# A change to a kernel

A Trainium2 kernel in Tile for eight cores. Each change is traced through the code before it is run; then its result is given, and at the end why.

## The inputs

From the reference program:

~~~python
D_MODEL = 1024
BATCH = 1
SEQ = 512
DEPTH = 1
GM_WIDTH = D_MODEL // 2
GM_GROUPS = 8
GM_CHUNK = 128
DIL_PAIRS = ((128, 1), (512, 4), (2048, 16))
N_DIL = len(DIL_PAIRS)
HEADS_PER_GROUP = 8
HEAD_DIM = 64
ATT_WIDTH = HEADS_PER_GROUP * HEAD_DIM
N_ATT_HEADS = N_DIL * HEADS_PER_GROUP
ATT_BLOCK = 128
NEG_INF = -1e30
REL_BUCKETS = 32
REL_MAX_EXACT = 16
REL_MAX_DIST = 2048
N_EXPERTS = 32
TOP_K = 4
D_EXPERT = D_MODEL
SWIGLU_LIMIT = 7.0
SWIGLU_ALPHA = 1.702
MOE_BLOCK = 128
DN_ALPHA = (2 * DEPTH) ** 0.25
DN_BETA = (8 * DEPTH) ** -0.25
LN_EPS = 1e-5
UV_COLS = 2 * GM_WIDTH
QKV_COLS = N_DIL * 3 * ATT_WIDTH
GATE_COLS = 2 * D_MODEL
IN_COLS = UV_COLS + QKV_COLS + GATE_COLS
kernel_name = "hybrid_gmlp_dilated_attn_moe_deepnorm"
_first_inputs = setup_float32
_narrow_inputs = setup_float32
~~~

The reference program's inputs, by name, type and shape, before any split over the cores:

~~~text
x: bfloat16 [1, 512, 1024]
c: bfloat16 [1, 1024]
w_ada: bfloat16 [1, 1024, 6144]
b_ada: bfloat16 [1, 6144]
w_in: bfloat16 [1, 1024, 7680]
gm_ln_g: bfloat16 [1, 512]
gm_ln_b: bfloat16 [1, 512]
gm_w_s: bfloat16 [1, 8, 128, 128]
gm_b_s: bfloat16 [1, 8, 128]
w_branch_a: bfloat16 [1, 512, 1024]
w_branch_b: bfloat16 [1, 512, 1024]
w_out: bfloat16 [1, 1024, 1024]
rel_bias: bfloat16 [32, 24]
ln1_g: bfloat16 [1, 1024]
ln1_b: bfloat16 [1, 1024]
w_router: bfloat16 [1, 1024, 32]
b_router: bfloat16 [1, 32]
w_gate: bfloat16 [1, 32, 1024, 1024]
b_gate: bfloat16 [1, 32, 1024]
w_up: bfloat16 [1, 32, 1024, 1024]
b_up: bfloat16 [1, 32, 1024]
w_down: bfloat16 [1, 32, 1024, 1024]
b_down: bfloat16 [1, 32, 1024]
ln2_g: bfloat16 [1, 1024]
ln2_b: bfloat16 [1, 1024]
~~~

## The kernel

This version passes the check below. Lines that stand in the diff are not repeated here, as marked.

~~~python
import math
import numpy as np
import ml_dtypes
import concourse.bass as bass
from concourse import mybir
BF = mybir.dt.bfloat16
F32 = mybir.dt.float32
AF = mybir.ActivationFunctionType
OP = mybir.AluOpType
AX = mybir.AxisListType
ALPHA = 2.0 ** 0.25
EPS = 1e-5
GROUPS = [list(range(8))]
ALL8 = ("core_a", "core_b", "hbm")
GRP = ("core_a", "core_b")
def input_shard_spec():
    return {
        "w_ada": (None, None, ALL8),
        "b_ada": (None, ALL8),
        "gm_ln_g": (None, ALL8),
        "gm_ln_b": (None, ALL8),
        "gm_w_s": (None, ALL8, None, None),
        "gm_b_s": (None, ALL8, None),
        "w_gate": (None, GRP, None, "hbm"),
        "w_up": (None, GRP, None, "hbm"),
        "w_down": (None, GRP, "hbm", None),
        "b_gate": (None, GRP, "hbm"),
        "b_up": (None, GRP, "hbm"),
    }
def _bucket(d):
    d = np.asarray(d)
    df = np.float32(d)
    large = 16 + (np.log(np.maximum(df, np.float32(16.0)) / np.float32(16.0)) / np.float32(math.log(128.0)) * np.float32(16.0))
    large = np.minimum(large.astype(np.int32), 31)
    return np.where(d < 16, d, large)
def _bias_onehots():
    def build(dist, valid):
        oh = np.zeros((33, len(dist)), np.float32)
        b = _bucket(np.maximum(dist, 0))
        for i in range(len(dist)):
            if valid[i]:
                oh[b[i], i] = 1.0
            else:
                oh[32, i] = 1.0
        return oh
    d0 = 511 - np.arange(1023)
    v0 = build(d0, (d0 >= 0) & (d0 <= 128))
    d1 = 127 - np.arange(255)
    v1 = build(d1 * 4, d1 >= 0)
    v2 = build(d1 * 4, (d1 >= 0) & (d1 % 4 == 0))
    pad = np.zeros((33, 1), np.float32)
    return np.concatenate([v0, pad, v1, pad, v2, pad], axis=1)
def kernel(tc, ins, outs):
    nc = tc.nc
    PE, DVE, ACT, POOL, SP = nc.tensor, nc.vector, nc.scalar, nc.gpsimd, nc.sync
    pid = nc.partition_id()
    eye = np.eye(128, dtype=np.float32)
    tril = np.tril(np.ones((128, 128), np.float32))
    cst = np.concatenate([eye, tril.T, np.ones((128, 128), np.float32), eye[::-1]], axis=1).astype(ml_dtypes.bfloat16)
    c_bf = nc.inline_tensor(cst, name="cst_bf")
    pair = np.zeros((128, 128), np.float32)
    for a in range(128):
        pair[a, a] = 0.5
        pair[a, a ^ 64] = 0.5
    c_f32 = nc.inline_tensor(np.concatenate([eye, pair], axis=1), name="cst_f32")
    c_oh = nc.inline_tensor(_bias_onehots().astype(ml_dtypes.bfloat16), name="cst_oh")
    vec_d = nc.dram_tensor("vec_d", [1536], BF)
    mod_d = nc.dram_tensor("mod_d", [48, 128], BF)
    w_d = nc.dram_tensor("w_d", [512, 32], F32)
# ... lines 70 to 84 stand in the diff
        SP.dma_start(out=c_row[:], in_=ins["c"][0].rearrange("(k p) -> k p", p=128))
        ACT.dma_start(out=cb[:], in_=c_bf[:, :])
        cf = pool.tile([128, 256], F32, name="cf")
        ACT.dma_start(out=cf[:], in_=c_f32[:, :])
# ... lines 89 to 101 stand in the diff
            src = w_in[0, k * 128:k * 128 + 128, 0:5632].rearrange("p (j c) -> p j c", c=512)[:, :, bass.ds(pid * 64, 64)]
            SP.dma_start(out=win[:, k, :, :], in_=src)
        for k in range(8):
            src = w_in[0, k * 128:k * 128 + 128, 5632:7680].rearrange("p (j c) -> p j c", c=1024)[:, :, bass.ds(pid * 128, 128)]
            SP.dma_start(out=wga[:, k, :, :], in_=src)
        tab = p1.tile([33, 3], BF, name="tab")
        DVE.memset(tab[32:33, :], -1e30)
        POOL.dma_start(out=tab[0:32, :], in_=ins["rel_bias"].rearrange("b (g h) -> b g h", h=8)[:, :, bass.ds(pid, 1)].rearrange("b g h -> b (g h)"), allow_slow_non_contiguous=True)
        oh = p1.tile([33, 1536], BF, name="oh")
        ACT.dma_start(out=oh[:], in_=c_oh[:, :])
        ws_n = p1.tile([128, 128], BF, name="ws_n")
        ACT.dma_start(out=ws_n[:], in_=ins["gm_w_s"][0, 0])
        bs_row = p1.tile([1, 128], BF, name="bs_row")
        ACT.dma_start(out=bs_row[:], in_=ins["gm_b_s"][0])
        gmg = p1.tile([128, 64], BF, name="gmg")
# ... lines 117 to 127 stand in the diff
                SP.dma_start(out=xo[h * 64 + t * 16:h * 64 + t * 16 + 16, :], in_=ins["x"][0, bass.ds(pid * 16 + t * 128, 16), h * 512:h * 512 + 512])
        lnv = pool.tile([128, 4, 512], BF, name="lnv")
        for i, nm in enumerate(("ln1_g", "ln1_b", "ln2_g", "ln2_b")):
            for h in range(2):
                SP.dma_start(out=lnv[h * 64:h * 64 + 64, i, :], in_=ins[nm][0, h * 512:h * 512 + 512].partition_broadcast(64))
        wrt = p1.tile([128, 8, 32], BF, name="wrt")
        SP.dma_start(out=wrt[:], in_=ins["w_router"][0].rearrange("(k p) e -> p k e", p=128))
        brt = p1.tile([1, 32], BF, name="brt")
        SP.dma_start(out=brt[:], in_=ins["b_router"][:, :])
        bdn = pool.tile([32, 1024], BF, name="bdn")
        SP.dma_start(out=bdn[:], in_=ins["b_down"][0])
        bgu_r = pool.tile([64, 128], BF, name="bgu_r")
        SP.dma_start(out=bgu_r[0:32, :], in_=ins["b_gate"][0].rearrange("e (m p) -> (e m) p", p=128))
        SP.dma_start(out=bgu_r[32:64, :], in_=ins["b_up"][0].rearrange("e (m p) -> (e m) p", p=128))
        cps = ps.tile([128, 8], BF, name="cps", tag="m0")
        PE.transpose(cps[:], c_row[:], ident[0:8, 0:8])
        cth = p1.tile([128, 8], F32, name="cth")
        csl = p1.tile([128, 8], BF, name="csl")
        ACT.activation(cth[:], cps[:], AF.Tanh, scale=0.5)
        DVE.scalar_tensor_tensor(cth[:], cth[:], 1.0, cps[:], OP.add, OP.mult)
        DVE.tensor_scalar(csl[:], cth[:], 0.5, None, OP.mult)
        mps = ps.tile([128, 6], F32, name="mps", tag="m1")
        PE.matmul(mps[:], lhsT=b_row[:], rhs=ident[0:6, 0:6], start=True, stop=False, skip_group_check=True)
        for k in range(8):
            for j in range(6):
                PE.matmul(mps[:, j:j + 1], lhsT=wada[:, k, j * 128:j * 128 + 128], rhs=csl[:, k:k + 1], start=False, stop=(k == 7 and j == 5), skip_group_check=True)
        mine = p1.tile([128, 6], F32, name="mine")
        DVE.tensor_copy(mine[:], mps[:])
        modT = pool.tile([128, 8, 6], F32, name="modT")
        with tc.collective(replica_groups=GROUPS, shared_outs=[modT[:]], sems=1) as cc:
            (s,) = cc.sems
            cc.remote_dma_broadcast_einops(modT[:], mine[:], remote_sem=s, repeat="R p f -> S p R f")
            cc.wait_inc(s, 16, acquire=[modT[:]])
        mt = modT[:].rearrange("p r f -> p (r f)")
        sc1 = p1.tile([128, 8], F32, name="sc1")
        DVE.tensor_scalar(sc1[:], mt[:, 8:16], 1.0, None, OP.add)
        mrp = ps.tile([48, 128], F32, name="mrp", tag="m0")
        PE.matmul(mrp[:], lhsT=mt, rhs=identf, start=True, stop=True)
        mrow = p1.tile([48, 128], BF, name="mrow")
        DVE.tensor_copy(mrow[:], mrp[:])
        SP.dma_start(out=mod_d[:, :], in_=mrow[:])
        modv = pool.tile([128, 4, 512], BF, name="modv")
# ... lines 170 to 175 stand in the diff
            PE.matmul(vp[:, 0:n], lhsT=tab[:, g:g + 1], rhs=oh[:, o:o + n], start=True, stop=True)
            DVE.tensor_copy(vrow[:, o:o + n], vp[:, 0:n])
        SP.dma_start(out=vec_d[:].unsqueeze(0), in_=vrow[:])
        B0 = p1.tile([128, 4, 512], BF, name="B0")
        B12 = p1.tile([128, 2, 128], BF, name="B12")
        va = vec_d[:]
# ... lines 182 to 188 stand in the diff
                DVE.bn_stats(stt[:, h, :], x[:, t, h * 512:h * 512 + 512])
            mv = p1.tile([128, 2], F32, name="mv", tag="mv", bufs=2)
# ... lines 191 to 201 stand in the diff
            else:
                ACT.activation(hT[:, k, :], src, AF.Identity, bias=mt[:, k:k + 1], scale=sc1[:, k:k + 1])
        def perm(ap):
            return ap.rearrange("p (l r) -> p r l", r=4)
        vgp = ps.tile([128, 4, 64], F32, name="vgp", tag="mm", bufs=2)
        for t in range(4):
            for k in range(8):
                PE.matmul(vgp[:, t, :], lhsT=hT[:, k, t * 128:t * 128 + 128], rhs=win[:, k, 1, :], start=(k == 0), stop=(k == 7))
        vg = p1.tile([128, 4, 64], F32, name="vg")
        ACT.activation(vg[:], vgp[:], AF.Gelu_apprx_tanh)
        vst = p1.tile([128, 4, 2], F32, name="vst")
        for t in range(4):
            st6 = p1.tile([128, 6], F32, name="st6", tag="st6", bufs=2)
            DVE.bn_stats(st6[:], vg[:, t, :])
            DVE.bn_aggr(vst[:, t, :], st6[:])
        vsa = p1.tile([128, 8, 8], F32, name="vsa")
        with tc.collective(replica_groups=GROUPS, shared_outs=[vsa[:]], sems=1) as cc:
            (s,) = cc.sems
            cc.remote_dma_broadcast_einops(vsa[:], vst[:].rearrange("p a b -> p (a b)"), remote_sem=s, repeat="R p f -> S p R f")
            cc.wait_inc(s, 16, acquire=[vsa[:]])
        up = ps.tile([64, 512], F32, name="up", tag="mm", bufs=2)
        for k in range(8):
            PE.matmul(up[:], lhsT=win[:, k, 0, :], rhs=hT[:, k, :], start=(k == 0), stop=(k == 7))
        uT = p1.tile([64, 512], BF, name="uT")
        ACT.activation(uT[:], up[:], AF.Gelu_apprx_tanh)
        gsend = p1.tile([128, 2, 512], BF, name="gsend")
        for a in range(2):
# ... lines 229 to 235 stand in the diff
        with tc.collective(replica_groups=GROUPS, shared_outs=[grecv[:]], sems=1) as cc:
# ... lines 237 to 244 stand in the diff
                PE.matmul(qp[:], lhsT=win[:, k, 2 + 3 * g:4 + 3 * g, :].rearrange("p a b -> p (a b)"), rhs=hT[:, k, :], start=(k == 0), stop=(k == 7))
            ACT.activation(qT[:, g, :].rearrange("p (r l) -> p r l", r=4), perm(qp[0:64, :]), AF.Copy, scale=0.125)
            if g == 0:
                DVE.tensor_copy(kT[:, g, :], qp[64:128, :])
            else:
                DVE.tensor_copy(kT[:, g, :].rearrange("p (r l) -> p r l", r=4), perm(qp[64:128, :]))
        V = p1.tile([128, 3, 4, 64], BF, name="V")
        for g in range(3):
            vp_ = ps.tile([128, 4, 64], F32, name="vp_", tag="mm", bufs=2)
            for t in range(4):
                for k in range(8):
# ... lines 256 to 264 stand in the diff
            for g in (1, 2):
                PE.matmul(S[:, 384 + 128 * g:512 + 128 * g], lhsT=qT[:, g, r * 128:r * 128 + 128], rhs=kT[:, g, r * 128:r * 128 + 128], start=False, stop=True, skip_group_check=True)
            nm = p1.tile([128, 1], F32, name="nm", tag="nm", bufs=2)
            DVE.reduce_max(nm[:], S[:, 0:768], axis=AX.X, negate=True)
            P = p1.tile([128, 6, 128], BF, name="P", tag="P", bufs=2)
            den = p1.tile([128, 1], F32, name="den", tag="den", bufs=2)
            ACT.activation(P[:].rearrange("p a b -> p (a b)"), S[:, 0:768], AF.Exp, bias=nm[:], accum_out=den[:])
            rd = p1.tile([128, 1], F32, name="rd", tag="rd", bufs=2)
            DVE.reciprocal(rd[:], den[:])
            PTp = ps.tile([128, 6, 128], BF, name="PTp", tag="tp", bufs=2)
            for j in range(6):
                PE.transpose(PTp[:, j, :], P[:, j, :], ident)
            PT = p1.tile([128, 6, 128], BF, name="PT", tag="PT", bufs=2)
            DVE.tensor_copy(PT[:, 0:3], PTp[:, 0:3])
            ACT.copy(PT[:, 3:6], PTp[:, 3:6])
            Op = ps.tile([128, 64], F32, name="Op", tag="m1")
            for j in range(6):
                rhs = V[:, 0, j, :] if j < 4 else V[:, j - 3, r, :]
                PE.matmul(Op[:], lhsT=PT[:, j, :], rhs=rhs, start=(j == 0), stop=(j == 5))
            Os = p1.tile([128, 64], BF, name="Os", tag="Os", bufs=2)
            DVE.tensor_scalar(Os[:], Op[:], rd[:], None, OP.mult)
            OTp = ps.tile([64, 128], BF, name="OTp", tag="m0")
            PE.transpose(OTp[:], Os[:], ident)
            ACT.copy(ysend[64:128].rearrange("p s (t q r) -> p t s q r", t=4, r=4)[:, :, :, :, r], OTp[:].rearrange("p (t s q) -> p t s q", t=4, s=8))
        mu = p1.tile([128, 8], F32, name="mu")
        sq = p1.tile([128, 8, 4], F32, name="sq")
        vs4 = vsa[:].rearrange("p r (t b) -> p r t b", b=2)
        DVE.tensor_tensor(sq[:], vs4[:, :, :, 0], vs4[:, :, :, 0], OP.mult)
        DVE.tensor_tensor(sq[:], sq[:], vs4[:, :, :, 1], OP.add)
        ex2 = p1.tile([128, 4], F32, name="ex2")
        DVE.reduce_sum(mu[:, 0:4], vs4[:, :, :, 0].rearrange("p r t -> p t r"), axis=AX.X)
        DVE.reduce_sum(ex2[:], sq[:].rearrange("p r t -> p t r"), axis=AX.X)
        DVE.tensor_scalar(mu[:, 0:4], mu[:, 0:4], 0.125, None, OP.mult)
        DVE.tensor_tensor(mu[:, 4:8], mu[:, 0:4], mu[:, 0:4], OP.mult)
        DVE.scalar_tensor_tensor(ex2[:], ex2[:], 0.125, mu[:, 4:8], OP.mult, OP.subtract)
        rstd(ex2[:], ex2[:])
        vn = p1.tile([128, 4, 64], F32, name="vn")
        vln = p1.tile([128, 4, 64], BF, name="vln")
        for t in range(4):
            DVE.tensor_scalar(vn[:, t, :], vg[:, t, :], mu[:, t:t + 1], ex2[:, t:t + 1], OP.subtract, OP.mult)
        DVE.tensor_tensor(vn[:], vn[:], gmg[:].unsqueeze(1).broadcast_to([128, 4, 64]), OP.mult)
        DVE.tensor_tensor(vln[:], vn[:], gmb[:].unsqueeze(1).broadcast_to([128, 4, 64]), OP.add)
        wsp = ps.tile([128, 128], BF, name="wsp", tag="m0")
        PE.transpose(wsp[:], ws_n[:], ident)
        wsT = p1.tile([128, 128], BF, name="wsT")
        DVE.tensor_tensor(wsT[:], wsp[:], triu, OP.mult)
        sp_ = ps.tile([64, 4, 128], F32, name="sp_", tag="mm", bufs=2)
        for t in range(4):
            PE.matmul(sp_[:, t, :], lhsT=ones[0:1, 0:64], rhs=bs_row[:], start=True, stop=False)
            PE.matmul(sp_[:, t, :], lhsT=vln[:, t, :], rhs=wsT[:], start=False, stop=True)
        DVE.tensor_tensor(ysend[0:64].rearrange("p s (t q) -> p t s q", t=4), sp_[:].rearrange("p t (s q) -> p t s q", s=8), uT[:].rearrange("p (t s q) -> p t s q", t=4, s=8), OP.mult)
        yrecv = p1.tile([128, 8, 64], BF, name="yrecv")
        with tc.collective(replica_groups=GROUPS, shared_outs=[yrecv[:]], sems=1) as cc:
            (s,) = cc.sems
            cc.remote_dma_broadcast_einops(yrecv[:], ysend[:], remote_sem=s, rearrange="R p S c -> S p R c")
            cc.wait_inc(s, 16, acquire=[yrecv[:]])
        Ap = ps.tile([128, 8, 64], F32, name="Ap", tag="mm", bufs=2)
        Bp = ps.tile([128, 8, 64], F32, name="Bp", tag="mm", bufs=2)
        for ct in range(8):
# ... lines 324 to 331 stand in the diff
        DVE.tensor_tensor(mT[:], m1[:], m2[:], OP.add)
        mix = ps.tile([128, 512], F32, name="mix", tag="mm", bufs=2)
        for ct in range(8):
            for h in range(2):
                PE.matmul(mix[h * 64:h * 64 + 64, :], lhsT=mT[:, ct, :], rhs=wout[:, ct, h * 512:h * 512 + 512], start=(ct == 0), stop=(ct == 7))
        def ln_stats(z, tagp):
            s6 = pool.tile([128, 6], F32, name="s6" + tagp)
            DVE.bn_stats(s6[:], z)
            a = pool.tile([128, 4], F32, name="a" + tagp)
            DVE.bn_aggr(a[:, 0:2], s6[:])
            DVE.tensor_tensor(a[:, 2:3], a[:, 0:1], a[:, 0:1], OP.mult)
            DVE.tensor_tensor(a[:, 3:4], a[:, 1:2], a[:, 2:3], OP.add)
            pp = ps.tile([128, 4], F32, name="pp" + tagp, tag="m1")
            PE.matmul(pp[:], lhsT=pairf, rhs=a[:], start=True, stop=True)
            b = pool.tile([128, 4], F32, name="b" + tagp)
            DVE.tensor_copy(b[:], pp[:])
            DVE.tensor_tensor(b[:, 1:2], b[:, 0:1], b[:, 0:1], OP.mult)
# ... lines 349 to 355 stand in the diff
        mu1, rs1 = ln_stats(z[:], "1")
        DVE.tensor_scalar(x1[:], z[:], mu1, rs1, OP.subtract, OP.mult)
        DVE.tensor_tensor(x1[:], x1[:], lnv[:, 0, :], OP.mult)
        DVE.tensor_tensor(x1[:], x1[:], lnv[:, 1, :], OP.add)
        mu2, rs2 = ln_stats(x1[:], "2")
        h2 = pool.tile([128, 512], BF, name="h2")
        DVE.tensor_scalar(z[:], x1[:], mu2, rs2, OP.subtract, OP.mult)
        DVE.scalar_tensor_tensor(z[:], modv[:, 2, :], 1.0, z[:], OP.add, OP.mult)
        DVE.tensor_tensor(h2[:], z[:], modv[:, 1, :], OP.add)
        h2p = ps.tile([128, 4, 128], BF, name="h2p", tag="tp", bufs=2)
        for j in range(4):
            PE.transpose(h2p[:, j, :], h2[:, j * 128:j * 128 + 128], ident)
        h2T = pool.tile([128, 4, 128], BF, name="h2T")
        DVE.tensor_copy(h2T[:], h2p[:])
        lg = ps.tile([64, 32], F32, name="lg", tag="m0")
        PE.matmul(lg[:], lhsT=ones[0:1, 0:64], rhs=brt[:], start=True, stop=False)
        for h in range(2):
            for j in range(4):
                PE.matmul(lg[:], lhsT=h2T[:, j, h * 64:h * 64 + 64], rhs=wrt[:, h * 4 + j, :], start=False, stop=(h == 1 and j == 3))
        ls = pool.tile([64, 32], F32, name="ls")
        DVE.tensor_copy(ls[:], lg[:])
        t8 = pool.tile([64, 8], F32, name="t8")
        DVE.max(t8[:], ls[:])
        ng = pool.tile([64, 1], F32, name="ng")
        DVE.tensor_scalar(ng[:], t8[:, 0:1], -1.0, None, OP.mult)
        ex = pool.tile([64, 32], F32, name="ex")
        ACT.activation(ex[:], ls[:], AF.Exp, bias=ng[:])
        em = pool.tile([64, 32], F32, name="em")
        sm = pool.tile([64, 1], F32, name="sm")
        DVE.scalar_tensor_tensor(em[:], ls[:], t8[:, 3:4], ex[:], OP.is_ge, OP.mult, accum_out=sm[:])
        DVE.reciprocal(sm[:], sm[:])
        wt = pool.tile([64, 32], F32, name="wt")
        DVE.tensor_scalar(wt[:], em[:], sm[:], None, OP.mult)
        wbf = pool.tile([64, 32], BF, name="wbf")
        DVE.tensor_copy(wbf[:], wt[:])
        wTp = ps.tile([32, 64], BF, name="wTp", tag="m0")
        PE.transpose(wTp[:], wbf[:], ident[0:64, 0:64])
        wT = pool.tile([32, 64], BF, name="wT")
        DVE.tensor_copy(wT[:], wTp[:])
# ... lines 395 to 421 stand in the diff
            wd = wpool.tile([128, 4, 1024], BF, name="wd", tag="wd")
# ... lines 423 to 476 stand in the diff
            for h in range(2):
                n += cc.remote_dma_broadcast_einops(oa[:, :, h * 512:h * 512 + 512], yo[h * 64:h * 64 + 64], remote_sem=s, repeat="R (t q) f -> S (R q) t f", sizes={"q": 16, "t": 4})
            cc.wait_inc(s, n, acquire=[oa[:]])
        SP.dma_start(out=outs[0][0].rearrange("(t p) d -> p t d", p=128), in_=oa[:])
~~~

## The check

Each version is built for the chip and then run in the instruction-level simulator with its race detector on. The run must end, and the outputs must be finite and agree with the reference within bounds. A version can fail by a data race, a semaphore race, a deadlock, NaN or inf, wrong values, a read of memory that it has not written, or a refusal by the build. The simulator fills memory that was never written with NaN and refuses most reads of bytes that still belong to an earlier tile. Tile gives a tile its slot at its first write; tiles of one tag take their slots in the order in which the code first writes them, while other ready work may be reordered; a deadlock over slots is found when the kernel is built. The race detector takes semaphore waits and drains, with what follows from them, as order. Queue order serves between TensorE's matmuls and transposes, except in the row-tile case below; on another engine it does not order a compute instruction's write after an earlier compute instruction's read, whatever the distance. It also counts as data races, when nothing orders them, two engines on one PSUM bank and 32-partition quadrant, reads included; two matmuls from different row tiles of one tiling mode into one bank and quadrant; and two Pool instructions in which different Q7 cores both read or both write the same 16 partitions, the cores being counted from each operand's start partition. A wait on an engine's compute instruction covers its earlier compute instructions. Most reads of SBUF or PSUM bytes last written under another tensor's name are refused, padding included.

## Change 1, to the kernel above

~~~diff
--- before.py
+++ after.py
@@ -70,15 +70,21 @@
     import contextlib
     with contextlib.ExitStack() as st:
         pool = st.enter_context(tc.sbuf_pool(name="main", bufs=1))
-        wpool = st.enter_context(tc.sbuf_pool(name="wexp", bufs=2))
+        wps = contextlib.ExitStack()
+        wpool = wps.enter_context(tc.sbuf_pool(name="wexp", bufs=4, side="right"))
         p1s = contextlib.ExitStack()
         p1 = p1s.enter_context(tc.sbuf_pool(name="p1", bufs=1))
         ps = st.enter_context(tc.psum_pool(name="ps", bufs=1))
+        psa = p1s.enter_context(tc.psum_pool(name="psa", bufs=1))
         mhalf = pool.tile([128, 4], F32, name="mhalf")
         POOL.memset(mhalf[:], -0.5)
         def rstd(out, var):
             DVE.tensor_scalar(out, var, EPS, None, OP.add)
             POOL.tensor_tensor(out, out, mhalf[:, 0:out.shape[1]], OP.pow)
+        io1 = pool.tile([128, 512], F32, name="io1")
+        POOL.iota(io1[:], [[1, 512]], base=1, channel_multiplier=0, allow_small_or_imprecise_dtypes=True)
+        iop = pool.tile([128, 8], F32, name="iop")
+        POOL.iota(iop[:], [[0, 8]], base=0, channel_multiplier=1, allow_small_or_imprecise_dtypes=True)
         cb = pool.tile([128, 512], BF, name="cb")
         ident, triu, ones, flip = cb[:, 0:128], cb[:, 128:256], cb[:, 256:384], cb[:, 384:512]
         c_row = p1.tile([8, 128], BF, name="c_row")
@@ -89,13 +95,13 @@
         identf, pairf = cf[:, 0:128], cf[:, 128:256]
         b_row = p1.tile([6, 128], BF, name="b_row")
         SP.dma_start(out=b_row[:], in_=ins["b_ada"][0].rearrange("(k p) -> k p", p=128))
-        wada = p1.tile([128, 8, 768], BF, name="wada")
+        wada = p1.tile([128, 8, 768], BF, name="wada", tag="big1")
         for kk in range(2):
             SP.dma_start(out=wada[:, kk * 4:kk * 4 + 4, :], in_=ins["w_ada"][0, kk * 512:kk * 512 + 512, :].rearrange("(k p) c -> p k c", p=128))
-        x = p1.tile([128, 4, 1024], BF, name="x")
+        x = p1.tile([128, 4, 1024], BF, name="x", tag="xq")
         for t in range(4):
             ACT.dma_start(out=x[:, t, :], in_=ins["x"][0, t * 128:t * 128 + 128, :])
-        win = p1.tile([128, 8, 11, 64], BF, name="win")
+        win = p1.tile([128, 8, 11, 64], BF, name="win", tag="big2")
         wga = p1.tile([128, 8, 2, 128], BF, name="wga")
         w_in = ins["w_in"]
         for k in range(8):
@@ -117,11 +123,6 @@
         gmb = p1.tile([128, 64], BF, name="gmb")
         ACT.dma_start(out=gmg[:], in_=ins["gm_ln_g"][0].partition_broadcast(128))
         ACT.dma_start(out=gmb[:], in_=ins["gm_ln_b"][0].partition_broadcast(128))
-        wbr = p1.tile([128, 8, 1024], BF, name="wbr")
-        SP.dma_start(out=wbr[0:64], in_=ins["w_branch_a"][0].rearrange("(r p) d -> p r d", p=64))
-        SP.dma_start(out=wbr[64:128], in_=ins["w_branch_b"][0].rearrange("(r p) d -> p r d", p=64))
-        wout = p1.tile([128, 8, 1024], BF, name="wout")
-        SP.dma_start(out=wout[:], in_=ins["w_out"][0].rearrange("(r p) d -> p r d", p=128))
         xo = p1.tile([128, 512], BF, name="xo")
         for h in range(2):
             for t in range(4):
@@ -170,6 +171,9 @@
         md = mod_d[:, :].rearrange("a b -> (a b)").rearrange("(v h f) -> h v f", h=2, f=512)
         for h in range(2):
             SP.dma_start(out=modv[h * 64:h * 64 + 64], in_=md[h, 2:6, :].partition_broadcast(64))
+        wbr = p1.tile([128, 8, 1024], BF, name="wbr", tag="big1")
+        SP.dma_start(out=wbr[0:64], in_=ins["w_branch_a"][0].rearrange("(r p) d -> p r d", p=64))
+        SP.dma_start(out=wbr[64:128], in_=ins["w_branch_b"][0].rearrange("(r p) d -> p r d", p=64))
         vrow = p1.tile([1, 1536], BF, name="vrow")
         for (g, o, n) in ((0, 0, 512), (0, 512, 512), (1, 1024, 256), (2, 1280, 256)):
             vp = ps.tile([1, 512], F32, name="vp", tag="m1")
@@ -182,7 +186,6 @@
         SP.dma_start(out=B0[:], in_=bass.AP(tensor=va.tensor, offset=3, ap=[[4, 128], [-1, 4], [1, 512]]))
         SP.dma_start(out=B12[:], in_=bass.AP(tensor=va.tensor, offset=1024, ap=[[1, 128], [256, 2], [1, 128]]))
         hT = p1.tile([128, 8, 512], BF, name="hT")
-        xn = p1.tile([128, 4, 1024], BF, name="xn")
         for t in range(4):
             stt = p1.tile([128, 2, 6], F32, name="stt", tag="stt", bufs=2)
             for h in range(2):
@@ -191,11 +194,11 @@
             DVE.bn_aggr(mv[:], stt[:].rearrange("p a b -> p (a b)"))
             rs = p1.tile([128, 1], F32, name="rs", tag="rs", bufs=2)
             rstd(rs[:], mv[:, 1:2])
-            DVE.tensor_scalar(xn[:, t, :], x[:, t, :], mv[:, 0:1], rs[:], OP.subtract, OP.mult)
+            DVE.tensor_scalar(x[:, t, :], x[:, t, :], mv[:, 0:1], rs[:], OP.subtract, OP.mult)
         for k in range(8):
             tp = ps.tile([128, 4, 128], BF, name="tp", tag="tp", bufs=2)
             for t in range(4):
-                PE.transpose(tp[:, t, :], xn[:, t, k * 128:k * 128 + 128], ident)
+                PE.transpose(tp[:, t, :], x[:, t, k * 128:k * 128 + 128], ident)
             src = tp[:].rearrange("p a b -> p (a b)")
             if k % 2 == 0:
                 DVE.tensor_scalar(hT[:, k, :], src, sc1[:, k:k + 1], mt[:, k:k + 1], OP.mult, OP.add)
@@ -229,7 +232,7 @@
             gp = ps.tile([128, 512], F32, name="gp", tag="mm", bufs=2)
             for k in range(8):
                 PE.matmul(gp[:], lhsT=wga[:, k, a, :], rhs=hT[:, k, :], start=(k == 0), stop=(k == 7))
-            gth = p1.tile([128, 512], F32, name="gth", tag="gth", bufs=2)
+            gth = p1.tile([128, 512], F32, name="gth", tag="f2", bufs=2)
             ACT.activation(gth[:], gp[:], AF.Tanh, scale=0.5)
             DVE.tensor_scalar(gsend[:, a, :].rearrange("p (s t q) -> p t s q", s=8, t=4), gth[:].rearrange("p (t s q) -> p t s q", t=4, s=8), 0.5, 0.5, OP.mult, OP.add)
         grecv = p1.tile([128, 8, 2, 64], BF, name="grecv")
@@ -237,8 +240,8 @@
             (s,) = cc.sems
             cc.remote_dma_broadcast_einops(grecv[:], gsend[:], remote_sem=s, rearrange="R p a (S c) -> S p R a c")
             cc.wait_inc(s, 16, acquire=[grecv[:]])
-        qT = p1.tile([64, 3, 512], BF, name="qT")
-        kT = p1.tile([64, 3, 512], BF, name="kT")
+        qk = p1.tile([64, 6, 512], BF, name="qk", tag="xq")
+        qT, kT = qk[:, 0:3, :], qk[:, 3:6, :]
         for g in range(3):
             qp = ps.tile([128, 512], F32, name="qp", tag="mm", bufs=2)
             for k in range(8):
@@ -256,9 +259,11 @@
                     lt = hT[:, k, t * 128:t * 128 + 128] if g == 0 else perm(hT[:, k, :])[:, t, :]
                     PE.matmul(vp_[:, t, :], lhsT=lt, rhs=win[:, k, 4 + 3 * g, :], start=(k == 0), stop=(k == 7))
             DVE.tensor_copy(V[:, g], vp_[:])
+        wout = p1.tile([128, 8, 1024], BF, name="wout", tag="big2")
+        SP.dma_start(out=wout[:], in_=ins["w_out"][0].rearrange("(r p) d -> p r d", p=128))
         ysend = p1.tile([128, 8, 64], BF, name="ysend")
         for r in range(4):
-            S = ps.tile([128, 1024], F32, name="S", tag="S")
+            S = psa.tile([128, 1024], F32, name="S", tag="S2")
             PE.matmul(S[:, 0:512], lhsT=flip, rhs=B0[:, r, :], start=True, stop=False)
             PE.matmul(S[:, 0:512], lhsT=qT[:, 0, r * 128:r * 128 + 128], rhs=kT[:, 0, :], start=False, stop=True)
             PE.matmul(S[:, 512:768], lhsT=flip, rhs=B12[:].rearrange("p a b -> p (a b)"), start=True, stop=False, skip_group_check=True)
@@ -324,8 +329,8 @@
             for R in range(8):
                 PE.matmul(Ap[:, ct, :], lhsT=wbr[0:64, R, ct * 128:ct * 128 + 128], rhs=yrecv[0:64, R, :], start=(R == 0), stop=(R == 7))
                 PE.matmul(Bp[:, ct, :], lhsT=wbr[64:128, R, ct * 128:ct * 128 + 128], rhs=yrecv[64:128, R, :], start=(R == 0), stop=(R == 7))
-        m1 = p1.tile([128, 8, 64], F32, name="m1_")
-        m2 = p1.tile([128, 8, 64], F32, name="m2_")
+        m1 = p1.tile([128, 8, 64], F32, name="m1_", tag="f2", bufs=2)
+        m2 = p1.tile([128, 8, 64], F32, name="m2_", tag="f2", bufs=2)
         mT = p1.tile([128, 8, 64], BF, name="mT")
         DVE.tensor_tensor(m1[:], Ap[:], grecv[:, :, 0, :], OP.mult)
         DVE.tensor_tensor(m2[:], Bp[:], grecv[:, :, 1, :], OP.mult)
@@ -349,7 +354,7 @@
             DVE.tensor_tensor(b[:, 2:3], b[:, 3:4], b[:, 1:2], OP.subtract)
             rstd(b[:, 2:3], b[:, 2:3])
             return b[:, 0:1], b[:, 2:3]
-        z = pool.tile([128, 512], F32, name="z")
+        z = p1.tile([128, 512], F32, name="z")
         x1 = pool.tile([128, 512], F32, name="x1")
         DVE.tensor_tensor(z[:], mix[:], modv[:, 0, :], OP.mult)
         DVE.scalar_tensor_tensor(z[:], xo[:], ALPHA, z[:], OP.mult, OP.add)
@@ -395,27 +400,85 @@
         bdp = ps.tile([128, 512], F32, name="bdp", tag="mm", bufs=2)
         for h in range(2):
             PE.matmul(bdp[h * 64:h * 64 + 64, :], lhsT=wT[:], rhs=bdn[:, h * 512:h * 512 + 512], start=True, stop=True)
-        bds = pool.tile([128, 512], F32, name="bds")
+        bds = pool.tile([128, 512], BF, name="bds")
         ACT.copy(bds[:], bdp[:])
         p1s.close()
+        psb = st.enter_context(tc.psum_pool(name="psb", bufs=2))
         p2 = st.enter_context(tc.sbuf_pool(name="p2", bufs=1))
-        h2a = p2.tile([128, 8, 8, 64], BF, name="h2a")
+        I32 = mybir.dt.int32
+        h2a = p2.tile([128, 4, 1024], BF, name="h2a")
         wdr = p2.tile([128, 4, 32], F32, name="wdr")
-        with tc.collective(replica_groups=GROUPS, shared_outs=[h2a[:], wdr[:]], sems=1) as cc:
-            (s,) = cc.sems
+        with tc.collective(replica_groups=GROUPS, shared_outs=[h2a[:], wdr[:]], sems=2) as cc:
+            s, s2 = cc.sems
+            n2 = cc.remote_dma_broadcast_einops(wdr[:], wt[:], remote_sem=s2, repeat="R (t q) e -> S (R q) t e", sizes={"t": 4, "q": 16})
             n = 0
             for h in range(2):
-                n += cc.remote_dma_broadcast_einops(h2a[:, h * 4:h * 4 + 4], h2T[:, :, h * 64:h * 64 + 64], remote_sem=s, repeat="R p j c -> S p j R c")
-            n += cc.remote_dma_broadcast_einops(wdr[:], wt[:], remote_sem=s, repeat="R (t q) e -> S (R q) t e", sizes={"t": 4, "q": 16})
-            cc.wait_inc(s, n, acquire=[h2a[:], wdr[:]])
+                n += cc.remote_dma_broadcast_einops(h2a[:, :, h * 512:h * 512 + 512], h2[h * 64:h * 64 + 64], remote_sem=s, repeat="R (t q) f -> S (R q) t f", sizes={"t": 4, "q": 16})
+            cc.wait_inc(s2, n2, acquire=[wdr[:]])
+            cc.wait_inc(s, n, acquire=[h2a[:]])
         bgp = ps.tile([128, 64], BF, name="bgp", tag="m0")
         PE.transpose(bgp[:], bgu_r[:], ident[0:64, 0:64])
         bgu = p2.tile([128, 64], F32, name="bgu")
         DVE.tensor_copy(bgu[:], bgp[:])
-        bu1 = p2.tile([128, 32], F32, name="bu1")
+        YL = 2560
         wown = p2.tile([128, 4, 8], F32, name="wown")
         DVE.tensor_copy(wown[:], wdr[:, :, bass.ds((pid // 2) * 8, 8)])
-        acc = p2.tile([128, 4, 1024], F32, name="acc")
+        mk = p2.tile([128, 4, 8], BF, name="mk")
+        DVE.tensor_scalar(mk[:], wown[:], 0.0, None, OP.is_gt)
+        inf = p2.tile([128, 224], BF, name="inf")
+        POOL.memset(inf[:], 0.0)
+        infv = inf[:, 0:96].rearrange("p (t e c) -> p t e c", t=4, e=8)
+        DVE.tensor_copy(infv[:, :, :, 0], iop[:].unsqueeze(1).broadcast_to([128, 4, 8]))
+        for t in range(4):
+            POOL.memset(infv[:, t, :, 1], float(t))
+        DVE.tensor_scalar(infv[:, :, :, 2], wown[:], 1.0 / 1.702, None, OP.mult)
+        cum = ps.tile([128, 4, 8], F32, name="cum", tag="m0")
+        for t in range(4):
+            for t2 in range(t):
+                PE.matmul(cum[:, t, :], lhsT=ones, rhs=mk[:, t2, :], start=(t2 == 0), stop=False)
+            PE.matmul(cum[:, t, :], lhsT=triu, rhs=mk[:, t, :], start=(t == 0), stop=True)
+        cnt = ps.tile([128, 8], F32, name="cnt", tag="m1")
+        for t in range(4):
+            PE.matmul(cnt[:], lhsT=ones, rhs=mk[:, t, :], start=(t == 0), stop=(t == 3))
+        sl1 = p2.tile([128, 4, 8], F32, name="sl1")
+        DVE.tensor_tensor(sl1[:], cum[:], mk[:], OP.mult)
+        cn = p2.tile([1, 8], F32, name="cn")
+        DVE.tensor_copy(cn[:], cnt[0:1, :])
+        onr = p2.tile([1, 8], F32, name="onr")
+        POOL.memset(onr[:], 1.0)
+        cs = p2.tile([1, 8], F32, name="cs")
+        DVE.tensor_tensor_scan(cs[:], onr[:], cn[:], 0.0, OP.mult, OP.add)
+        ri = p2.tile([1, 32], I32, name="ri")
+        DVE.tensor_scalar(ri[:, 0:8], cn[:], 1.0, None, OP.max)
+        DVE.tensor_tensor(ri[:, 8:16], cs[:], cn[:], OP.subtract)
+        DVE.tensor_copy(ri[:, 16:17], cs[:, 7:8])
+        ET = mybir.EngineType
+        shr = {}
+        offs = {}
+        for e in range(8):
+            for eng, et in ((PE, ET.PE), (DVE, ET.DVE), (ACT, ET.Activation)):
+                v = nc.values_load(ri[0:1, e:e + 1], engines=[et], min_val=1, max_val=512, skip_runtime_bounds_check_because="counts of 512 tokens")
+                sr = eng.shape_register(e)
+                eng.move_shape([sr], [[(1, v)]])
+                shr[et, e] = sr
+            for et in (ET.DVE, ET.Activation):
+                offs[et, e] = nc.values_load(ri[0:1, 8 + e:9 + e], engines=[et], min_val=0, max_val=2048, skip_runtime_bounds_check_because="sum of counts")
+        tot = nc.values_load(ri[0:1, 16:17], engines=[ET.DVE], min_val=0, max_val=2048, skip_runtime_bounds_check_because="sum of counts")
+        YT = p2.tile([128, 8, YL], BF, name="YT")
+        POOL.memset(YT[:], 0.0)
+        rowp = p2.tile([3, YL], BF, name="rowp")
+        POOL.memset(rowp[:], 0.0)
+        ubuf = [p2.tile([128, 512], BF, name="ub%d" % i) for i in range(2)]
+        sbuf_ = [p2.tile([128, 512], BF, name="sb%d" % i) for i in range(2)]
+        for b_ in ubuf + sbuf_:
+            POOL.memset(b_[:], 0.0)
+        def dyn(ap, et, e):
+            return ap.shape_from_register(shr[et, e])
+        ys = p2.tile([128, 8, 512], BF, name="ys")
+        POOL.memset(ys[:], 0.0)
+        rs_ = p2.tile([3, 512], BF, name="rs_")
+        POOL.memset(rs_[:], 0.0)
+        wts = []
         for e in range(8):
             wg = wpool.tile([128, 8, 512], BF, name="wg", tag="wg")
             wu = wpool.tile([128, 8, 512], BF, name="wu", tag="wu")
@@ -423,54 +486,116 @@
             SP.dma_start(out=wg[:], in_=ins["w_gate"][0, e].rearrange("(k p) f -> p k f", p=128))
             SP.dma_start(out=wu[:], in_=ins["w_up"][0, e].rearrange("(k p) f -> p k f", p=128))
             SP.dma_start(out=wd[:], in_=ins["w_down"][0, e].rearrange("(k p) f -> p k f", p=128))
-            aT = p2.tile([128, 4, 4, 8, 16], BF, name="aT", tag="aT", bufs=2)
+            wts.append((wg, wu, wd))
+        def gather(e):
+            P = p2.tile([128, 4, 512], BF, name="P2", tag="P2")
+            for t in range(4):
+                DVE.tensor_scalar(dyn(P[:, t, :], ET.DVE, e), dyn(io1[:], ET.DVE, e), sl1[:, t, e:e + 1], None, OP.is_equal)
+            XT = p2.tile([128, 8, 512], BF, name="XT", tag="XT")
+            for k in range(8):
+                xp = ps.tile([128, 512], F32, name="xp", tag="tp", bufs=2)
+                for t in range(4):
+                    PE.matmul(dyn(xp[:], ET.PE, e), lhsT=h2a[:, t, k * 128:k * 128 + 128], rhs=dyn(P[:, t, :], ET.PE, e), start=(t == 0), stop=(t == 3))
+                if k % 2 == 0:
+                    DVE.tensor_copy(dyn(XT[:, k, :], ET.DVE, e), dyn(xp[:], ET.DVE, e))
+                else:
+                    ACT.activation(dyn(XT[:, k, :], ET.Activation, e), dyn(xp[:], ET.Activation, e), AF.Copy)
+            rp = ps.tile([128, 512], F32, name="rp", tag="m1")
+            for t in range(4):
+                PE.matmul(dyn(rp[:], ET.PE, e), lhsT=inf[:, (t * 8 + e) * 3:(t * 8 + e) * 3 + 128], rhs=dyn(P[:, t, :], ET.PE, e), start=(t == 0), stop=(t == 3))
+            DVE.tensor_copy(dyn(rs_[:], ET.DVE, e), dyn(rp[0:3, :], ET.DVE, e))
+            DVE.tensor_copy(rowp[:, bass.ds(offs[ET.DVE, e], 512)], rs_[:])
+            return XT
+        def gateup(e, XT):
+            wg, wu, wd = wts[e]
+            aT = p2.tile([128, 4, 512], BF, name="aT", tag="aT")
             for m in range(4):
                 gp = ps.tile([128, 512], F32, name="gp2", tag="mm", bufs=2)
                 for k in range(8):
-                    PE.matmul(gp[:], lhsT=wg[:, k, m * 128:m * 128 + 128], rhs=h2a[:, k].rearrange("p r c -> p (r c)"), start=(k == 0), stop=(k == 7))
+                    PE.matmul(dyn(gp[:], ET.PE, e), lhsT=wg[:, k, m * 128:m * 128 + 128], rhs=dyn(XT[:, k, :], ET.PE, e), start=(k == 0), stop=(k == 7))
                 up2 = ps.tile([128, 512], F32, name="up2", tag="mm", bufs=2)
                 for k in range(8):
-                    PE.matmul(up2[:], lhsT=wu[:, k, m * 128:m * 128 + 128], rhs=h2a[:, k].rearrange("p r c -> p (r c)"), start=(k == 0), stop=(k == 7))
-                gs = p2.tile([128, 512], F32, name="gs", tag="gs", bufs=2)
-                DVE.tensor_scalar(gs[:], gp[:], bgu[:, e * 4 + m:e * 4 + m + 1], 7.0, OP.add, OP.min)
-                sg = p2.tile([128, 512], F32, name="sg", tag="sg", bufs=2)
-                ACT.activation(sg[:], gs[:], AF.Silu, scale=1.702)
-                us = p2.tile([128, 512], F32, name="us", tag="us", bufs=2)
-                DVE.tensor_scalar(us[:], up2[:], bgu[:, 32 + e * 4 + m:33 + e * 4 + m], 7.0, OP.add, OP.min)
-                DVE.tensor_scalar(us[:], us[:], -7.0, 1.0, OP.max, OP.add)
-                DVE.scalar_tensor_tensor(aT[:, m].rearrange("p t r q -> p r t q"), us[:].rearrange("p (r t q) -> p r t q", r=8, t=4), 1.0 / 1.702, sg[:].rearrange("p (r t q) -> p r t q", r=8, t=4), OP.mult, OP.mult) if False else None
-                DVE.tensor_tensor(us[:], us[:], sg[:], OP.mult)
-                ACT.activation(aT[:, m].rearrange("p t r q -> p r t q"), us[:].rearrange("p (r t q) -> p r t q", r=8, t=4), AF.Copy, scale=1.0 / 1.702)
-            for t in range(4):
-                for h in range(2):
-                    yp = ps.tile([128, 512], F32, name="yp", tag="S")
-                    for m in range(4):
-                        PE.matmul(yp[:], lhsT=aT[:, m, t].rearrange("p r q -> p (r q)"), rhs=wd[:, m, h * 512:h * 512 + 512], start=(m == 0), stop=(m == 3))
-                    dst = acc[:, t, h * 512:h * 512 + 512]
-                    if e == 0:
-                        DVE.tensor_scalar(dst, yp[:], wown[:, t, e:e + 1], None, OP.mult)
-                    else:
-                        DVE.scalar_tensor_tensor(dst, yp[:], wown[:, t, e:e + 1], dst, OP.mult, OP.add)
-        accb = p2.tile([128, 4, 1024], BF, name="accb")
-        DVE.tensor_copy(accb[:], acc[:])
-        prt = p2.tile([128, 8, 512], BF, name="prt")
+                    PE.matmul(dyn(up2[:], ET.PE, e), lhsT=wu[:, k, m * 128:m * 128 + 128], rhs=dyn(XT[:, k, :], ET.PE, e), start=(k == 0), stop=(k == 7))
+                gs = p2.tile([128, 512], F32, name="gs", tag="gs", bufs=3)
+                us = p2.tile([128, 512], F32, name="us", tag="gs", bufs=3)
+                ub, sb = ubuf[m % 2], sbuf_[m % 2]
+                DVE.tensor_scalar(dyn(gs[:], ET.DVE, e), dyn(gp[:], ET.DVE, e), bgu[:, e * 4 + m:e * 4 + m + 1], 7.0, OP.add, OP.min)
+                ACT.activation(dyn(sb[:], ET.Activation, e), dyn(gs[:], ET.Activation, e), AF.Silu, scale=1.702)
+                DVE.tensor_scalar(dyn(us[:], ET.DVE, e), dyn(up2[:], ET.DVE, e), bgu[:, 32 + e * 4 + m:33 + e * 4 + m], 7.0, OP.add, OP.min)
+                DVE.tensor_scalar(dyn(ub[:], ET.DVE, e), dyn(us[:], ET.DVE, e), -7.0, 1.0, OP.max, OP.add)
+                POOL.tensor_tensor(aT[:, m, :], ub[:], sb[:], OP.mult)
+            return aT
+        def down(e, aT):
+            wg, wu, wd = wts[e]
+            for k in range(8):
+                yp = psb.tile([128, 512], F32, name="yp", tag="S", bufs=2)
+                for m in range(4):
+                    PE.matmul(dyn(yp[:], ET.PE, e), lhsT=wd[:, m, k * 128:k * 128 + 128], rhs=dyn(aT[:, m, :], ET.PE, e), start=(m == 0), stop=(m == 3))
+                if k % 2 == 0:
+                    DVE.tensor_copy(dyn(ys[:, k, :], ET.DVE, e), dyn(yp[:], ET.DVE, e))
+                else:
+                    ACT.activation(dyn(ys[:, k, :], ET.Activation, e), dyn(yp[:], ET.Activation, e), AF.Copy)
+            DVE.tensor_copy(YT[:, :, bass.ds(offs[ET.DVE, e], 512)], ys[:])
+        XT = gather(0)
+        for e in range(8):
+            aT = gateup(e, XT)
+            if e < 7:
+                XT = gather(e + 1)
+            down(e, aT)
+        DVE.memset(YT[:, :, bass.ds(tot, 512)], 0.0)
+        DVE.memset(rowp[:, bass.ds(tot, 512)], 0.0)
+        wps.close()
+        p3 = st.enter_context(tc.sbuf_pool(name="p3", bufs=1))
+        cols = p3.tile([128, 16, 3], F32, name="cols")
+        cp = ps.tile([128, 16, 3], F32, name="cp", tag="m0")
+        for b in range(16):
+            PE.matmul(cp[:, b, :], lhsT=rowp[:, b * 128:b * 128 + 128], rhs=ident[0:3, 0:3], start=True, stop=True)
+        DVE.tensor_copy(cols[:], cp[:])
+        tok = p3.tile([128, 16], F32, name="tok")
+        DVE.scalar_tensor_tensor(tok[:], cols[:, :, 1], 128.0, cols[:, :, 0], OP.mult, OP.add)
+        DVE.tensor_scalar(tok[:], tok[:], 1.0, None, OP.add)
+        y = p3.tile([128, 16, 1024], BF, name="y")
+        PT2 = p3.tile([128, 16, 512], BF, name="PT2")
+        for b in range(16):
+            DVE.tensor_scalar(PT2[:, b, :], io1[:], tok[:, b:b + 1], cols[:, b, 2:3], OP.is_equal, OP.mult)
+            for hh in range(2):
+                tp2 = ps.tile([128, 512], F32, name="tp2", tag="mm", bufs=2)
+                for k in range(4):
+                    PE.matmul(tp2[:, k * 128:k * 128 + 128], lhsT=YT[:, hh * 4 + k, b * 128:b * 128 + 128], rhs=ident, start=True, stop=True)
+                if hh == 0:
+                    DVE.tensor_copy(y[:, b, 0:512], tp2[:])
+                else:
+                    ACT.copy(y[:, b, 512:1024], tp2[:])
+        accb = p3.tile([128, 4, 1024], BF, name="accb")
+        for t in range(4):
+            for h in range(2):
+                op = psb.tile([128, 512], F32, name="op", tag="S", bufs=2)
+                for b in range(16):
+                    PE.matmul(op[:], lhsT=PT2[:, b, t * 128:t * 128 + 128], rhs=y[:, b, h * 512:h * 512 + 512], start=(b == 0), stop=(b == 15))
+                if h == 0:
+                    DVE.tensor_copy(accb[:, t, 0:512], op[:])
+                else:
+                    ACT.copy(accb[:, t, 512:1024], op[:])
+        prt = p3.tile([128, 8, 512], BF, name="prt")
         with tc.collective(replica_groups=GROUPS, shared_outs=[prt[:]], sems=1) as cc:
             (s,) = cc.sems
             n = 0
             for h in range(2):
                 n += cc.remote_dma_broadcast_einops(prt[h * 64:h * 64 + 64], accb[:, :, h * 512:h * 512 + 512], remote_sem=s, rearrange="R (S q) t f -> S (t q) R f", sizes={"q": 16})
             cc.wait_inc(s, n, acquire=[prt[:]])
-        ff = p2.tile([128, 512], F32, name="ff")
-        DVE.reduce_sum(ff[:], prt[:].rearrange("p r f -> p f r"), axis=AX.X)
-        DVE.tensor_tensor(ff[:], ff[:], bds[:], OP.add)
+        ffp = ps.tile([128, 512], F32, name="ffp", tag="mm", bufs=2)
+        for R in range(8):
+            PE.matmul(ffp[:], lhsT=ident, rhs=prt[:, R, :], start=(R == 0), stop=(R == 7))
+        ff = p3.tile([128, 512], F32, name="ff")
+        DVE.tensor_tensor(ff[:], ffp[:], bds[:], OP.add)
         DVE.tensor_tensor(ff[:], ff[:], modv[:, 3, :], OP.mult)
         DVE.scalar_tensor_tensor(ff[:], x1[:], ALPHA, ff[:], OP.mult, OP.add)
         mu3, rs3 = ln_stats(ff[:], "3")
         DVE.tensor_scalar(ff[:], ff[:], mu3, rs3, OP.subtract, OP.mult)
         DVE.tensor_tensor(ff[:], ff[:], lnv[:, 2, :], OP.mult)
-        yo = p2.tile([128, 512], BF, name="yo")
+        yo = p3.tile([128, 512], BF, name="yo")
         DVE.tensor_tensor(yo[:], ff[:], lnv[:, 3, :], OP.add)
-        oa = p2.tile([128, 4, 1024], BF, name="oa")
+        oa = p3.tile([128, 4, 1024], BF, name="oa")
         with tc.collective(replica_groups=GROUPS, shared_outs=[oa[:]], sems=1) as cc:
             (s,) = cc.sems
             n = 0
~~~

### Trace

**Step 1, the hunks in order.**
- Setup: `wexp` goes to 4 buffers on the right side. `psa` (PSUM) lives in `p1s`. `io1` holds 1..512 and `iop` the partition number.
- `big1` is shared by `wada` and `wbr`, `xq` by `x` and `qk`, `big2` by `win` and `wout`. `xn` goes and `x` is normalised in place.
- `f2` is shared by `gth`, `m1_` and `m2_`. S moves to `psa` tag S2. `z` moves to `p1`, and `bds` becomes BF16.
- After `p1s.close()`: `psb`, a token-major `h2a`, two semaphores, masks, prefix counts, registers, then gather, gateup and down per expert with shape registers.
- Tail: `wps.close()`, `p3`, transposition of YT, a weighted scatter matmul, and an identity-matmul reduction of `prt`.

**Step 2, PSUM banks.** `ps` has m0 1, m1 1, mm 2 and tp 2, so 6 banks. S is 1024 fp32, 4 KiB, 2 banks in `psa`: 8 in all. After the close, `psb` has tag S with bufs=2: 8 again. `xp` in tp is 2 KiB, one bank. Fits.

**Step 3, SBUF, first phase, in bytes, tiles rounded to 32.**
- main: mhalf 32, io1 2048, iop 32, cb 1024, cf 1024, lnv 4096, bdn 2048, bgu_r 256, modT 192, modv 4096, x1 2048, h2 1024, h2T 1024, bds 1024, router tiles 800, ln_stats 288. Total 21056.
- p1: c_row and b_row 512, big1 16384, xq 8192, big2 16384, wga 4096; tab to brt 5472; cth to mrow 384; vrow, B0, B12 and hT 15872; LayerNorm temporaries 256; vg to ysend, with f2 at 4096, 13152; attention temporaries 6592; the rest, with z, 6080. Total 93376.
- wexp: (8192+8192+8192)*4 = 98304.

The sum is 212736. The Trainium skill's SBUF page gives 224 KiB less 16 KiB, about 208 KiB; count on about 212,800. Slack is less than 100 bytes, so it fits under this rounding; any hidden constant tile would endanger it.

**Step 4, SBUF, second phase.** p2: h2a 8192, the small tiles to `ri` 1760, YT 40960, rowp 5120, ub and sb 4096, ys 8192, rs_ 1024, P2 4096, XT 8192, aT 4096, gs 6144; 91872. With main and wexp: 211232, under the limit. Once `wps` closes, p3 needs about 77 KB against 98304 freed.

**Step 5, shared tags.** Does a second tile overwrite a live first one?
- `wada` is last read by the `mps` matmuls, before `wbr` is loaded in code order.
- `x` is last read by `PE.transpose(tp[:, t, :], x[...` and `qk` is first written after the transposes.
- `win` is last read at `rhs=win[:, k, 4 + 3 * g, :]`, immediately ahead of `wout`.
- f2 has two slots: gth, gth, m1_, m2_. Both gth reads precede m1.

`z` is last read in forming h2, before the close. Tile orders all of these.

**Step 6, token layout.** `"R (t q) f -> S (R q) t f"` puts token t*128+R*16+q at partition R*16+q, column t. `wdr` uses the same pattern, so rows agree. Each semaphore has its own count and wait: s2 meets n2, s meets the sum of two sends. No foreign increment reaches either.

**Step 7, slots.** `triu` is `tril.T`, so `lhsT=triu` sums k<=m, an inclusive prefix. Trip t=0: one matmul, start and stop. t=2: ones with start at t2=0, ones, then triu with stop. t=3 likewise. Each group closes before the next starts, so the cleared bits harm no open sum. Slots are 1-based like `io1`; unselected tokens have sl1 0 and match nothing. A VectorE product takes one PSUM input, `cum`, and SBUF `mk`: legal.

**Step 8, registers.** Counts are clamped to at least 1, and 512 tokens keep them at most 512. Offsets are cs-cn with unclamped cn, at most 2048. `ri` columns 0..16 are written before any load. The shape-register calls depend on the builder; the Trainium skill does not say how many there are.

**Step 9, unwritten bytes.** P, XT, xp, gp, up2, gs, us and yp are written and read with the same count for an expert. Full-width reads are `ub`, `sb`, `rs_` and `ys`, all zeroed earlier on POOL; stale columns are finite. `aT` is written at full width. `inf` is read to column 93+128=221 of 224, zeroed. YT and rowp are zeroed throughout.

**Step 10, stale columns in YT.** Expert 0 writes columns 0..511; expert 1 writes 512 from offset c0, which covers everything stale after c0. In the middle, each end offs+512 is no less than the one before. After expert 7, stale columns lie in tot..tot+511, cleared by `DVE.memset(YT[:, :, bass.ds(tot, 512)], 0.0)`; tot+512 <= 2560. With count 0 the one written column is overwritten or cleared. `rowp` follows the same argument.

**Step 11, deadlock.** All weight loads stand in the code before the first gather. wg for e=4 needs the slot of e=0, freed by gateup(0). Does anything gateup(0) needs stand behind it on SP? Its own loads are earlier, and the h2a exchange is earlier in the code. XT has one slot, and gather(e+1) comes after gateup(e) has read it. aT(e+1) is written after down(e). gs and us alternate over three slots in write order. No cycle appears.

**Step 12, Pool and PSUM conflicts.** Every POOL operand starts at partition 0, so cores align, and none is in PSUM. The `cp` matmuls have K=3, all in row tile 0. Copies out of PSUM are tile dependencies of the matmuls.

**Step 13, arithmetic.** aT holds (u+1)*silu(1.702g), and `inf` carries weight/1.702, so the scale is right. Row 0 and row 1 are small integers exact in BF16; tok = 128t+p+1 matches `io1`. Empty slots have weight 0 and zero y. YT[p,k,slot] transposes to y[slot, k*128+p]. Scatter gives token by feature as `accb` had, and the `prt` exchange keeps its pattern. The identity matmuls sum eight parts in fp32. BF16 roundings are few.

**Step 14, weighing.** No certain fault was found. The riskiest access is the dynamic-offset write into YT with stale columns, closed by the monotone ends and the memset at `tot`. What remains is the small space margin and the shape-register builder rules, both refusals if they fail. The forecast is a pass.

Verdict before the run: it passes the check (chance of passing: 73 in 100).

### Result

The version passed the check.

## Why change 1 passed

A near version read memory that it had not written, or went out of bounds:

~~~text
concourse.bass_interp.WorkerFailure: Worker process crashed during simulation: 1 (exit code 1), 2 (exit code 1), 3 (exit code 1), 4 (exit code 1), 5 (exit code 1), 6 (exit code 1), 7 (exit code 1), 8 (exit code 1)
Worker 1 raised RuntimeError: Attempt to read data for psum tensor rp_1352 (id: 64) accessed memory that's potentially conflicting with
- vp_278 (line 179, id: 5)
- vp_284 (line 179, id: 7)
- Op_739 (line 285, id: 40)
~~~

From that version to this one (the hunks that bear on the fault; 2 others are left out):

~~~diff
--- before.py
+++ after.py
@@ -475,4 +475,9 @@
         def dyn(ap, et, e):
             return ap.shape_from_register(shr[et, e])
+        ys = p2.tile([128, 8, 512], BF, name="ys")
+        POOL.memset(ys[:], 0.0)
+        rs_ = p2.tile([3, 512], BF, name="rs_")
+        POOL.memset(rs_[:], 0.0)
+        wts = []
         for e in range(8):
             wg = wpool.tile([128, 8, 512], BF, name="wg", tag="wg")
@@ -497,5 +504,9 @@
             for t in range(4):
                 PE.matmul(dyn(rp[:], ET.PE, e), lhsT=inf[:, (t * 8 + e) * 3:(t * 8 + e) * 3 + 128], rhs=dyn(P[:, t, :], ET.PE, e), start=(t == 0), stop=(t == 3))
-            DVE.tensor_copy(rowp[:, bass.ds(offs[ET.DVE, e], 512)], rp[0:3, :])
+            DVE.tensor_copy(dyn(rs_[:], ET.DVE, e), dyn(rp[0:3, :], ET.DVE, e))
+            DVE.tensor_copy(rowp[:, bass.ds(offs[ET.DVE, e], 512)], rs_[:])
+            return XT
+        def gateup(e, XT):
+            wg, wu, wd = wts[e]
             aT = p2.tile([128, 4, 512], BF, name="aT", tag="aT")
             for m in range(4):
@@ -519,7 +533,14 @@
                     PE.matmul(dyn(yp[:], ET.PE, e), lhsT=wd[:, m, k * 128:k * 128 + 128], rhs=dyn(aT[:, m, :], ET.PE, e), start=(m == 0), stop=(m == 3))
                 if k % 2 == 0:
-                    DVE.tensor_copy(YT[:, k, bass.ds(offs[ET.DVE, e], 512)], yp[:])
+                    DVE.tensor_copy(dyn(ys[:, k, :], ET.DVE, e), dyn(yp[:], ET.DVE, e))
                 else:
-                    ACT.copy(YT[:, k, bass.ds(offs[ET.Activation, e], 512)], yp[:])
+                    ACT.activation(dyn(ys[:, k, :], ET.Activation, e), dyn(yp[:], ET.Activation, e), AF.Copy)
+            DVE.tensor_copy(YT[:, :, bass.ds(offs[ET.DVE, e], 512)], ys[:])
+        XT = gather(0)
+        for e in range(8):
+            aT = gateup(e, XT)
+            if e < 7:
+                XT = gather(e + 1)
+            down(e, aT)
         DVE.memset(YT[:, :, bass.ds(tot, 512)], 0.0)
         DVE.memset(rowp[:, bass.ds(tot, 512)], 0.0)
~~~

The easiest place to break was the width of each PSUM read against what the matmuls wrote. In `gather`, `PE.matmul(dyn(rp[:], ET.PE, e)` writes only the expert's count of columns. `rp` shares tag `m1` with `vp`, `Op` and others, so columns past the count still hold an earlier tile's bytes. The check refuses such a read; that rule comes from the check and the message.

The near version copied `rp[0:3, :]`, all 512 columns, into `rowp`. Its message names `rp` against `vp` and `Op`, both `m1` tiles. This version reads `dyn(rp[0:3, :], ET.DVE, e)`, the written width, into `rs_`. `rs_` was zeroed, so its full-width copy into `rowp` is legal.

`yp` had the same fault in the near version, `yp[:]` read whole after dynamic-width matmuls, though its run stopped at `rp`. `dyn(yp[:], ...)` into the zeroed `ys` cures it.

Older columns in `ys` and `rs_` are finite. The next expert's 512-column write covers those past its offset, and the two memsets at `tot` clear the last ones, before the scatter reads them. On a chip the near version's stale columns would be overwritten or cleared in the same way, so wrong results there are not to be expected (not run).

The trace in hindsight. The forecast was right. Step 9 decided it, together with step 10: equal counts on dynamic writes and reads, zeroed staging tiles, then overwriting and clearing. Step 9's list, "P, XT, xp, gp, up2, gs, us and yp", leaves out `rp`, the tile of the near failure; it has `rs_` but never closes the read that fills it. Step 14 accordingly put the risk in the `YT` write rather than in the PSUM read. The byte sums recount: 212736 before the close, 211232 after it, 77056 for `p3`. The pass settles the small space margin and the shape-register question for this build; step 8 rested on builder behaviour not printed.

To carry over. When matmuls begin to write a run-time number of columns into a reused PSUM slot, check that every read of that tile has the same run-time width, and that any full-width copy comes from memory written in full beforehand.
